# A change to a kernel

A Trainium2 kernel in Tile. Each change is traced through the code before it is run; then its result is given, and at the end why.

## The inputs

From the reference program:

~~~python
D_MODEL = 1024
BATCH = 1
SEQ = 512
DEPTH = 2
HEAD_DIM = 64
N_Q_HEADS = 8
N_KV_HEADS = 2
GQA_GROUP = N_Q_HEADS // N_KV_HEADS
WINDOW = 128
ROPE_THETA = 10000.0
RET_HEADS = 4
RET_QK_DIM = 128
RET_V_DIM = 2 * RET_QK_DIM
RET_CHUNK = 128
RET_THETA = 10000.0
D_FF = 4 * D_MODEL
EPS = 1e-6
ATT_Q = N_Q_HEADS * HEAD_DIM
ATT_KV = N_KV_HEADS * HEAD_DIM
RET_QK = RET_HEADS * RET_QK_DIM
RET_V = RET_HEADS * RET_V_DIM
SPLIT_SIZES = (ATT_Q, ATT_KV, ATT_KV, RET_QK, RET_QK, RET_V, RET_V, D_MODEL, D_MODEL)
W_IN = sum(SPLIT_SIZES)
SPLIT_POINTS = tuple(int(v) for v in np.cumsum(SPLIT_SIZES)[:-1])
kernel_name = "hybrid_swa_sink_retention_gated"
_drawn_inputs = setup_inputs
def setup_inputs(seed: int = 0) -> dict:
    key = jax.random.key(seed)
    ks = jax.random.split(key, 12)
    f32 = jnp.float32
    def nrm(k, shape, fan_in):
        return jax.random.normal(k, shape, f32) * (fan_in ** -0.5)
    return {
        "x": jax.random.normal(ks[0], (BATCH, SEQ, D_MODEL), f32),
        "g_mix": 1.0 + 0.05 * jax.random.normal(ks[1], (DEPTH, D_MODEL), f32),
        "w_in": nrm(ks[2], (DEPTH, D_MODEL, W_IN), D_MODEL),
        "sinks": 0.5 * jax.random.normal(ks[3], (DEPTH, N_Q_HEADS), f32),
        "w_a": nrm(ks[4], (DEPTH, ATT_Q, D_MODEL), ATT_Q),
        "w_b": nrm(ks[5], (DEPTH, RET_V, D_MODEL), RET_V),
        "w_out": nrm(ks[6], (DEPTH, D_MODEL, D_MODEL), D_MODEL),
        "g_mlp": 1.0 + 0.05 * jax.random.normal(ks[7], (DEPTH, D_MODEL), f32),
        "w_up": nrm(ks[8], (DEPTH, D_MODEL, D_FF), D_MODEL),
        "w_down": nrm(ks[9], (DEPTH, D_FF, D_MODEL), D_FF),
        "g_final": 1.0 + 0.05 * jax.random.normal(ks[10], (D_MODEL,), f32),
    }
def setup_inputs(seed=0):
    import zlib
    import numpy as np
    out = dict(_drawn_inputs(seed))
    spreads = {}
    factors = {'sinks': 7.584}
    for name, (base, spread) in spreads.items():
        noise = np.random.default_rng([zlib.crc32(name.encode()), seed]).standard_normal(out[name].shape)
        drawn = base * np.exp(spread * noise) if base else spread * noise
        out[name] = __import__('jax').numpy.asarray(drawn.astype(out[name].dtype))
    for name, factor in factors.items():
        out[name] = (out[name] * factor).astype(out[name].dtype)
    return out
~~~

## The kernel

This version passes the check below. Parts that the changes do not touch are left out, as marked.

~~~python
from contextlib import ExitStack
from functools import partial
import numpy as np
import concourse.bass as bass
import concourse.tile as tile
from concourse import mybir
from concourse._compat import with_exitstack
from concourse.masks import make_identity
F32 = mybir.dt.float32
F32R = mybir.dt.float32r
AF = mybir.ActivationFunctionType
ALU = mybir.AluOpType
AX = mybir.AxisListType
PSUM = bass.MemoryType.PSUM
P = 128
T = 512
D = 1024
KD = D // P
DEPTH = 2
NB = T // P
HEAD_DIM = 64
N_Q = 8
N_KV = 2
RET_HEADS = 4
RET_QK = 128
RET_V = 256
D_FF = 4096
EPS = 1e-6
MASKED = -3.0e38
O_Q = 0
O_K = O_Q + N_Q * HEAD_DIM
O_V = O_K + N_KV * HEAD_DIM
O_RQ = O_V + N_KV * HEAD_DIM
O_RK = O_RQ + RET_HEADS * RET_QK
O_RV = O_RK + RET_HEADS * RET_QK
O_RG = O_RV + RET_HEADS * RET_V
O_GA = O_RG + RET_HEADS * RET_V
O_GB = O_GA + D
N_IN = 46
UNIT = 1024
WARM = 10
PACE = 0.8
DEEP = 3
DELAY = 2
ASIDE = 48
FIRST_WIDE, LAST_WIDE = 6, 32
BETWEEN = (0, 2, 4, 5)
PARKED = ((("w_b", 0), ("w_b", 2), ("w_out", 6), ("w_up", 4), ("w_up", 6), ), (("w_b", 0), ("w_b", 2), ("w_out", 6), ("w_up", 4), ("w_up", 6), ))
PAIR_US, PLAIN_US = 2.45, 5.45
THREE = ()
BY_DMA = (
# ... lines 52 to 58 left out
H = T // 2
CROSSED = (0, 1, 4, 5, 2, 3, 6, 7)
def paired_rows(layer):
    return 6 if layer in THREE else 4
def unit_order(layer):
    def plain(name, *at):
        return [(name, i) for i in range(*at)]
    def pairs(src, *firsts):
        return [("pair", j, part, src) for j in firsts for part in range(4)]
# ... lines 68 to 82 left out
def mlp_sequence():
    seq = [("first", 0, 0), ("pair", 0, 2), ("pair", 0, 3)]
    for q in range(3):
        for i in range(4):
            seq += [("down", q, i), ("pair", q + 1, i)]
    return seq + [("last", 3, 0)]
def wide(chunk):
    return FIRST_WIDE <= chunk < LAST_WIDE
class Slots:
    def __init__(self, tiles):
        self.free = [[(t, i) for i in range(4)] for t in tiles]
    def one(self):
        part = [f for f in self.free if 0 < len(f) < 4]
        f = min(part, key=len) if part else next(f for f in self.free if f)
        return f.pop(0)
    def four(self):
        i = next(i for i, f in enumerate(self.free) if len(f) == 4)
        got, self.free[i] = self.free[i], []
        return got[0][0], got
    def give(self, *slots):
        for s in slots:
            own = [f for f in self.free if f and f[0][0] is s[0]]
            if own:
                own[0].append(s)
            else:
                next(f for f in self.free if not f).append(s)
def view(slot):
    return slot[0][:, slot[1], :]
@with_exitstack
def decoder(ctx, tc, xT, x_first, w_in, w_a, w_b, w_out, w_up, w_down, tables, decay, band, triangles, g_last, out):
    nc = tc.nc
    weights = {"w_in": w_in, "w_a": w_a, "w_b": w_b, "w_out": w_out, "w_up": w_up, "w_down": w_down}
    const = ctx.enter_context(tc.tile_pool(name="const", bufs=1))
    wpool = ctx.enter_context(tc.tile_pool(name="wpool", bufs=3))
    tmp = ctx.enter_context(tc.tile_pool(name="tmp", bufs=6))
    small = ctx.enter_context(tc.tile_pool(name="small", bufs=6))
    dram = ctx.enter_context(tc.tile_pool(name="dram", bufs=1, space=bass.MemoryType.DRAM))
    ps_mm = ctx.enter_context(tc.tile_pool(name="ps_mm", bufs=5, space=PSUM))
    ps_aux = ctx.enter_context(tc.tile_pool(name="ps_aux", bufs=3, space=PSUM))
    def f32(ap):
        return ap.bitcast(F32)
    def temp(name="t"):
        return tmp.tile([P, T], F32, tag="t", name=name)
    def big(name, dtype=F32):
        return tmp.tile([P, 2, T], dtype, tag="big", name=name, bufs=7)
    def bank(pool, name):
        return pool.tile([P, T], F32, tag=pool.name, name=name)
    n_gain, n_sink = 2 * DEPTH * KD, DEPTH * N_Q
    little_x = const.tile([P, P + KD * T], F32, name="x")
# ... lines 132 to 136 left out
    slots = Slots([const.tile([P, 4, T], F32R, name=f"r{i}") for i in range(14)])
    spill, aside = (dram.tile([P, KD, T], F32, name=n) for n in ("spill", "aside"))
    order = [(layer, *u) for layer in range(DEPTH) for u in unit_order(layer)]
    raws, parts, homes = {}, {}, []
    state = {"next": 0, "loaded": 0, "split": 0}
    def halves(i):
        return (slice(0, UNIT // 2), slice(UNIT // 2, UNIT)) if i < 3 else (slice(0, UNIT),)
    last_low = []
    def raw_tile():
        return wpool.tile([P, UNIT], F32, tag="raw", name="raw")
    x_next = [1]
    def load_x():
        k = x_next[0]
        x_next[0] += 1
        nc.sync.dma_start(x[:, k, :], xT[:, k, :])
    def load_until(n):
        while state["loaded"] < min(n, len(order)):
# ... lines 154 to 157 left out
            else:
                raws[i] = raw_tile()
                for at in halves(i):
                    queue = nc.scalar if i == 0 and at.start == 0 else nc.sync
                    load = queue.dma_start(raws[i][:, at], weights[name][layer, j][:, at]).ins
                    if queue is nc.sync:
# ... lines 164 to 166 left out
            state["loaded"] += 1
            if by_dma and by_dma[0][0] <= starts[i]:
                with tc.issue_after(last_load[0]):
                    add_up(*by_dma.pop(0)[1:])
    LEFT, RIGHT = slice(0, UNIT // 2), slice(UNIT // 2, UNIT)
    made = [(layer, *at) for layer, own in enumerate(PARKED) for at in own] + [(layer, *at) for _, layer, at in BY_DMA]
    park = {at: dram.tile([P, 4, T], F32, name="sums_%d_%s_%d" % at) for at in made}
    def is_parked(i):
        return order[i][1] == "pair" and (order[i][0], order[i][4], order[i][2]) in park
    starts, last_load = [0.0], []
    for u in order:
        starts.append(starts[-1] + (PAIR_US if u[1] == "pair" else PLAIN_US))
    by_dma = list(BY_DMA)
    def add_up(layer, at):
        src, j = at
        one, two = (weights[src][layer, j + a] for a in range(2))
        s = [park[layer, src, j][:, n, :] for n in range(4)]
        nc.sync.dma_start(s[0], two[:, RIGHT])
        nc.sync.dma_start(s[2], two[:, RIGHT])
        nc.gpsimd.dma_start(s[0], two[:, LEFT], accum_op=ALU.add)
        nc.gpsimd.dma_start(s[2], one[:, LEFT], accum_op=ALU.add)
        nc.gpsimd.dma_start(s[1], s[0])
        nc.gpsimd.dma_start(s[1], one[:, LEFT], accum_op=ALU.add)
        nc.gpsimd.dma_start(s[3], s[1])
        nc.gpsimd.dma_start(s[3], one[:, RIGHT], accum_op=ALU.add)
    def load_part(i):
        layer, _, j, part, src = order[i]
        one, two = (weights[src][layer, j + a] for a in range(2))
        if is_parked(i):
            sums = park[layer, src, j]
            raws[i] = raw_tile()
            sides = ((one[:, LEFT], sums[:, 0, :]), (sums[:, 1, :], one[:, RIGHT]), (sums[:, 2, :], sums[:, 3, :]), (two[:, LEFT],))
            for side, part_of in zip((LEFT, RIGHT), sides[part]):
                last_load[:] = [nc.sync.dma_start(raws[i][:, side], part_of).ins]
            return
# ... lines 202 to 206 left out
        elif part == 1:
            raws[i] = big("raw2").rearrange("p a t -> p (a t)")
            nc.sync.dma_start(raws[i][:, RIGHT], one[:, RIGHT])
    def raws_ahead(layer, src, j):
        two = [big("ahead").rearrange("p a t -> p (a t)") for _ in range(2)]
        for b, w in enumerate(two):
            nc.sync.dma_start(w, weights[src][layer, j + b])
        return two
    def sums_ahead(at, two):
        w1, w2 = two
        s1 = temp("ahead1")
        nc.vector.tensor_tensor(s1, w2[:, RIGHT], w2[:, LEFT], ALU.add)
        nc.vector.tensor_tensor(w2[:, RIGHT], w1[:, LEFT], w2[:, RIGHT], ALU.add)
        nc.vector.tensor_tensor(w1[:, LEFT], s1, w1[:, LEFT], ALU.add)
        nc.vector.tensor_tensor(w1[:, RIGHT], w1[:, RIGHT], w1[:, LEFT], ALU.add)
        for n, part in enumerate((s1, w1[:, LEFT], w2[:, RIGHT], w1[:, RIGHT])):
            nc.sync.dma_start(park[at][:, n, :], part)
    def add_part(i):
# ... lines 225 to 231 left out
        elif part == 2:
            raws[i] = big("raw3").rearrange("p a t -> p (a t)")
            w1, w2, z2 = raws[i - 2], raws[i + 1], raws[i - 1]
            nc.vector.tensor_tensor(raws[i][:, LEFT], w1[:, LEFT], w2[:, RIGHT], ALU.add)
            nc.vector.tensor_tensor(raws[i][:, RIGHT], z2[:, RIGHT], z2[:, LEFT], ALU.add)
    def split_until(n):
        while state["split"] < min(n, len(order)):
            i = state["split"]
            load_until(i + 3)
            paired = order[i][1] == "pair"
            if paired and not is_parked(i):
                add_part(i)
            raw = raws[i]
            if homes and i >= len(order) - len(homes):
                home = homes[len(order) - 1 - i]
                hi, lo = (home[:, 2 * a : 2 * a + 2, :].rearrange("p a t -> p (a t)") for a in range(2))
            else:
                first = (ASIDE, ASIDE) if paired else (0, 0)
                if paired and order[i][4] == "w_up" and wide(order[i][2]):
                    first = (ASIDE, 0)
                hi, lo = (
                    wpool.tile([P, UNIT + P], F32R, tag=n, name=n)[:, a : a + UNIT] for n, a in zip(("hi", "lo"), first)
                )
            for at in (LEFT,) if paired and order[i][3] == 3 else halves(i):
                if i == 0 and at.start == 0:
                    nc.vector.tensor_copy(hi[:, at], raw[:, at])
                else:
                    nc.scalar.activation(hi[:, at], raw[:, at], AF.Copy)
                last_low[:] = [nc.vector.tensor_tensor(lo[:, at], raw[:, at], f32(hi[:, at]), ALU.subtract).ins]
            raws.pop(i - 3 if paired and not is_parked(i) else i, None)
            parts[i] = (hi, lo)
            state["split"] += 1
    def unit(name, layer):
        i = state["next"]
        assert order[i][:2] == (layer, name), (order[i], layer, name)
        state["next"] += 1
        split_until(i + 3)
        return parts.pop(i)
# ... lines 270 to 272 left out
    ones = const.tile([P, P], F32R, name="ones")
# ... lines 274 to 277 left out
    for _ in range(WARM):
        nc.tensor.matmul(warm.rearrange("p (a b) -> p a b", b=P), ones, ones.unsqueeze(1).broadcast_to([P, 4, P]), start=True, stop=True)
    mask = const.tile([P, 2 * P], F32, name="mask")
    nc.sync.dma_start(mask, band)
    nc.sync.dma_start(keep, triangles)
    ident = const.tile([P, P], F32, name="ident")
# ... lines 284 to 289 left out
    def products(ps, pairs, start, stop, resume=False):
        n = len(pairs)
        for i, ((ah, al), (bh, bl)) in enumerate(pairs):
            more = {"skip_group_check": True} if resume else {}
            nc.tensor.matmul(ps, ah, bh, start=start and i == 0, stop=False, **more)
            nc.tensor.matmul(ps, ah, bl, start=False, stop=False, **more)
            nc.tensor.matmul(ps, al, bh, start=False, stop=stop and i == n - 1, **more)
    def split(hi, lo, src, scale=None):
        if scale is None:
            nc.scalar.activation(hi, src, AF.Copy)
            nc.vector.tensor_tensor(lo, src, f32(hi), ALU.subtract)
        else:
            nc.scalar.activation(hi, src, AF.Copy, scale=scale)
            nc.vector.scalar_tensor_tensor(lo, src, scale, f32(hi), ALU.mult, ALU.subtract)
    xs, x_homes = [], []
    def new_input():
        x_homes[:] = [slots.four() for _ in range(KD // 2)]
        xs[:] = [(x_homes[k // 2][0][:, k % 2, :], x_homes[k // 2][0][:, 2 + k % 2, :]) for k in range(KD)]
    def old_input():
        for t in x_homes:
            slots.give(*t[1])
    background = []
    credit = [0.0]
    def advance(rate=1.0):
        credit[0] += rate
        while credit[0] >= 1.0:
            credit[0] -= 1.0
            while background:
                try:
                    next(background[0])
                    break
                except StopIteration:
                    background.pop(0)
    def drain():
        while background:
            advance()
    def chunk(name, layer, moving, evacuate, rate=1.0):
        hi, lo = unit(name, layer)
        n = len(moving)
        ps = bank(ps_mm, "mm")
        pairs = [((hi[:, k * P : (k + 1) * P], lo[:, k * P : (k + 1) * P]), moving[k]) for k in range(n)]
        advance(rate)
        products(ps, pairs[: n // 2], True, False)
        advance(rate)
        products(ps, pairs[n // 2 :], False, True)
        evacuate(ps)
    def group(name, layer, moving, evacuates, meanwhile=None):
        banks = [bank(ps_mm, "mm") for _ in range(4)]
        for u in range(4):
            hi, lo = unit(name, layer)
            for j in range(2):
                k = 2 * u + j
                for c, ps in enumerate(banks):
                    cols = slice(j * T + c * P, j * T + (c + 1) * P)
                    products(ps, [((hi[:, cols], lo[:, cols]), moving[k])], k == 0, k == KD - 1)
            if meanwhile and u in meanwhile:
                meanwhile[u]()
        return [partial(evacuate, ps) for ps, evacuate in zip(banks, evacuates)]
    def all_of(steps):
        for step in steps:
            step()
    def two_chunks(name, layer, moving, evacuates):
        banks = [bank(ps_mm, "mm") for _ in range(2)]
        for u in range(2):
            hi, lo = unit(name, layer)
            for j in range(4):
                k = 4 * u + j
                for c, ps in enumerate(banks):
                    cols = slice((2 * j + c) * P, (2 * j + c + 1) * P)
                    products(ps, [((hi[:, cols], lo[:, cols]), moving[k])], k == 0, k == KD - 1)
        for ps, evacuate in zip(banks, evacuates):
            evacuate(ps)
    def square_sum(acc, src, first):
        if first:
            nc.scalar.activation(acc, src, AF.Square)
        else:
            sq = temp("sq")
            nc.scalar.activation(sq, src, AF.Square)
            nc.vector.tensor_tensor(acc, acc, sq, ALU.add)
    def sum_parts(acc, folded=True):
        sh = tmp.tile([P, T], F32R, tag="sh", name="sh", bufs=1)
        if folded:
            upper, lower = slice(0, P // 2), slice(P // 2, P)
            rest = temp("rest")[upper, :]
            nc.scalar.activation(rest, acc[lower, :], AF.Copy)
            nc.vector.tensor_tensor(rest, rest, acc[upper, :], ALU.add)
            split(sh[upper, :], sh[lower, :], rest)
            return [sh]
        sl = tmp.tile([P, T], F32R, tag="sl", name="sl", bufs=1)
        split(sh, sl, acc)
        return [sh, sl]
    def inverse_rms_apart(both, n, dest):
        ps = bank(ps_aux, "ssq")
        for i, part in enumerate(both):
            nc.tensor.matmul(ps, ones, part, start=i == 0, stop=i == len(both) - 1)
        own = temp("own")[:, :P]
        for b in range(NB):
            rows, cols = slice(32 * b, 32 * b + 32), slice(b * P, (b + 1) * P)
            nc.scalar.activation(own[rows, :], ps[rows, cols], AF.Sqrt, bias=eps[rows, :], scale=1.0 / n)
        nc.vector.reciprocal(own, own)
        row = dram.tile([NB, P], F32, tag="row", name="row", bufs=2)
        nc.sync.dma_start(row, own[0 : P : P // NB, :])
        nc.sync.dma_start(dest, row.rearrange("b t -> (b t)").unsqueeze(0).broadcast_to([P, T]))
    def inverse_rms_halved(both, n, dest):
        ps = bank(ps_aux, "ssq")
        for i, part in enumerate(both):
            nc.tensor.matmul(ps, ones, part, start=i == 0, stop=i == len(both) - 1)
        own = temp("own")[:, : T // 2]
        sides = [(slice(a * P // 2, (a + 1) * P // 2), slice(a * T // 2, (a + 1) * T // 2)) for a in range(2)]
        for rows, cols in sides:
            nc.scalar.activation(own[rows, :], ps[rows, cols], AF.Sqrt, bias=eps[rows, :], scale=1.0 / n)
        nc.vector.reciprocal(own, own)
        for rows, cols in sides:
            for there, _ in sides:
                nc.scalar.activation(dest[there, cols], own[rows, :], AF.Copy)
    def inverse_rms(both, n, dest):
        ps = bank(ps_aux, "ssq")
        for i, part in enumerate(both):
            nc.tensor.matmul(ps, ones, part, start=i == 0, stop=i == len(both) - 1)
        nc.scalar.activation(dest, ps, AF.Sqrt, bias=eps, scale=1.0 / n)
        nc.vector.reciprocal(dest, dest)
    acc_of = {}
    def scaled_input(k, which):
        split(*xs[k], x[:, k, :], gain[:, which * KD + k : which * KD + k + 1])
    def squared_input(k, which):
        if k == 0:
            acc_of[which] = tmp.tile([P, T], F32, tag="acc", name="acc", bufs=1)
        square_sum(acc_of[which], x[:, k, :], k == 0)
    class Rms:
        def __init__(self, which, folded):
            self.which, self.folded = which, folded
        def prepare(self):
            self.parts = sum_parts(acc_of.pop(self.which), self.folded)
        def finish(self):
            self.value = tmp.tile([P, T], F32, tag="rstd", name="rstd", bufs=2)
            (inverse_rms if self.folded else inverse_rms_halved)(self.parts, D, self.value)
    def end(layer, uT):
        homes.extend(slots.four()[0] for _ in range(4))
        gains = [temp("gains") for _ in range(2)]
        for f in range(2):
            nc.sync.dma_start(gains[f], g_last[:, f * T : (f + 1) * T])
        two = [big("x0") for _ in range(2)]
        x0 = [two[b // 2][:, b % 2, :] for b in range(NB)]
        sums = [small.tile([P, 8], F32, tag="st", name="st") for _ in range(NB)]
        def turned(f, b, at=slice(0, T)):
            pt = bank(ps_aux, "xT")[:, : at.stop - at.start]
            for i, c in enumerate(range(at.start // P, at.stop // P)):
                nc.tensor.transpose(pt[:, i * P : (i + 1) * P], x[:, 4 * f + c, b * P : (b + 1) * P], ident)
            return pt
        def multiply(ps, k, b, weights, start, stop, resume=False, at=slice(0, T)):
            hi, lo = weights
            cols, rows = slice((k % 2) * T + at.start, (k % 2) * T + at.stop), slice(b * P, (b + 1) * P)
            products(ps, [(tuple(m[:, rows] for m in uT[k]), (hi[:, cols], lo[:, cols]))], start, stop, resume)
# ... lines 443 to 445 left out
        for u in range(4):
            weights = unit("w_down", layer)
            split_until(state["next"] + 2 + u)
            for j in range(2):
                k = 2 * u + j
                for b, ps in enumerate(banks):
                    multiply(ps, k, b, weights, k == 0, k == KD - 1)
        H = T // 2
        steps = [(b, at) for b in range(NB) for at in ((slice(0, T),) if b < NB - 1 else (slice(0, H), slice(H, T)))]
        def seeded(b, at):
            ps = bank(ps_mm, "mm")[:, : at.stop - at.start]
            nc.scalar.activation(ps, turned(1, b, at), AF.Copy)
            return ps
# ... lines 459 to 466 left out
        for i, (b, at) in enumerate(steps):
# ... lines 468 to 490 left out
    def layer_body(layer):
        g_mix, g_mlp = 2 * layer, 2 * layer + 1
        rms_mix, rms_mlp = Rms(g_mix, True), Rms(g_mlp, False)
        def rstd():
            return rms_mix.value
        def forms_home():
            t = slots.four()
            form = t[0].rearrange("p a (b t) -> p (a b) t", t=H).rearrange("p (j k s) t -> p j k s t", k=2, s=2)
            return t, form
        def sum_input(by_form, b, ks):
            (b11, b12), (b21, b22) = ((t[:, :, :H], t[:, :, H:]) for t in b)
            f = [big("sums").rearrange("p a (b t) -> p (a b) t", t=H) for _ in range(2)]
            t1, t2, t3, t4 = f[0][:, 0:2, :], f[0][:, 2:4, :], f[1][:, 0:2, :], f[1][:, 2:4, :]
            def parts_of_forms(j):
                t = by_form[2 * (j // 2) + ks // 2]
                return [t[:, :, :, s, :] for s in range(2)]
            nc.vector.tensor_tensor(t1, b12, b11, ALU.subtract)
            nc.vector.tensor_tensor(t2, b22, t1, ALU.subtract)
            split(*parts_of_forms(0), f[0].rearrange("p (j k) t -> p j k t", k=2), -1.0)
            nc.vector.tensor_tensor(t3, b22, b12, ALU.subtract)
            nc.vector.tensor_tensor(t4, t2, b21, ALU.subtract)
            split(*parts_of_forms(2), f[1].rearrange("p (j k) t -> p j k t", k=2))
        def scaled_pair(ks, which):
            b = [big("xg") for _ in range(2)]
            for part, g in ((0, ks), (1, ks + 4)):
                for i in range(2):
                    col = which * KD + g + i
                    nc.scalar.activation(b[part][:, i, :], x[:, g + i, :], AF.Copy, scale=gain[:, col : col + 1])
            return b
        def form_of(by_form):
            return lambda j: [by_form[2 * (j // 2) + k // 2][:, j % 2, k % 2, :, :] for k in range(4)]
        def block(half, tokens):
            at = slice(tokens * H, tokens * H + H)
            return [x_homes[k // 2][0][:, k % 2 :: 2, at] for k in range(4 * half, 4 * half + 4)]
        FIRST, SECOND = slice(0, H), slice(H, T)
        def narrow_pair(pool, step, form, block, put):
            def multiply(ps, weights, left, moving, start=True):
                hi, lo = weights
                cols = [slice((0 if left else 4 * P) + k * P, (0 if left else 4 * P) + (k + 1) * P) for k in range(4)]
                pairs = [((hi[:, c], lo[:, c]), m if isinstance(m, tuple) else (m[:, 0, :], m[:, 1, :])) for c, m in zip(cols, moving)]
                products(ps, pairs, start, True, not start)
            b, a, e = (bank(pool, "mm")[:, :H] for _ in range(3))
            eu, z = temp("eu"), big("z")
            part = unit("pair", layer)
            multiply(a, part, True, block(0, 0))
# ... lines 536 to 558 left out
        def scaled_tables(i):
            raw, t = big("rawtab"), big("tab")
            nc.sync.dma_start(raw, tables[:, 2 * i : 2 * i + 2, :])
            nc.vector.tensor_tensor(t, raw, rstd().unsqueeze(1).broadcast_to([P, 2, T]), ALU.mult)
            return [t[:, j, :] for j in range(2)]
        def rotate(ps, tabs, early=False):
            a, b = temp("rot"), temp("rot2")
            nc.scalar.activation(b[0:64, :], ps[64:128, :], AF.Copy)
            nc.scalar.activation(b[64:128, :], ps[0:64, :], AF.Copy)
            if early:
                nc.scalar.activation(a, ps, AF.Copy)
            nc.vector.tensor_tensor(a, a if early else ps, tabs[0], ALU.mult)
            nc.vector.tensor_tensor(b, b, tabs[1], ALU.mult)
            nc.vector.tensor_tensor(a, a, b, ALU.add)
            return a
# ... lines 574 to 581 left out
        rcol = small.tile([P, NB], F32, tag="rcol", name="rcol", bufs=2)
        def stats():
            rms_mix.finish()
            attn_tabs.extend(scaled_tables(0))
        def squares():
            for k in range(KD):
                squared_input(k, g_mix)
        def stats_first():
            rms_mix.prepare()
            stats()
        def rstd_columns():
            for b in range(NB):
                own = temp("sm")[:, :P]
                nc.vector.tensor_tensor_reduce(
                    own, rstd()[:, b * P : (b + 1) * P], ident, 1.0, 0.0, ALU.mult, ALU.add, rcol[:, b : b + 1]
                )
        def beside(g, stack, src):
            for s in range(2):
                own, other = 64 * s + 32 * g, 64 * s + 32 - 32 * g
                nc.sync.dma_start(f32(stack)[other : other + 32, :], f32(src)[own : own + 32, :])
        def put_k(ps):
            r = rotate(ps, attn_tabs, layer == 0)
            lo = big("klo")[:, 0, :]
            for g in range(N_KV):
                nc.scalar.activation(kh[g], r, AF.Copy)
            nc.vector.tensor_tensor(lo, r, f32(kh[0]), ALU.subtract)
            for g in range(N_KV):
                nc.vector.tensor_scalar(kl[g], lo, half[:, g : g + 1], None, ALU.mult)
                beside(g, kh[g], kh[g])
        def put_v(ps):
            r = big("v")[:, 0, :]
            if layer == 0:
                nc.scalar.activation(r, ps, AF.Copy)
            nc.vector.tensor_tensor(r, r if layer == 0 else ps, rstd(), ALU.mult)
            v_box.append(r)
        def turn_v():
            r = v_box.pop()
            pt = bank(ps_aux, "vT")
            for b in range(NB):
                nc.tensor.transpose(pt[:, b * P : (b + 1) * P], r[:, b * P : (b + 1) * P], ident)
            for g in range(N_KV):
                own, other = slice(64 * g, 64 * g + 64), slice(64 - 64 * g, 128 - 64 * g)
                src = pt.rearrange("p (b e) -> p b e", e=P)[:, :, own]
                both = v_both[g].rearrange("p (b e) -> p b e", e=P)
                high = v_high[g].rearrange("p (b e) -> p b e", e=P)
                split(both[:, :, own], both[:, :, other], src)
                nc.scalar.activation(high[:, :, own], src, AF.Copy)
        qlo = []
        def put_q(c):
            def put(ps):
                r = rotate(ps, attn_tabs, layer == 0 and c < 2)
                if c % 2 == 0:
                    qlo[:] = [big("qlo")]
                lo = qlo[0][:, c % 2, :]
                for g in range(N_KV):
                    nc.scalar.activation(q_s[g][:, c, :], r, AF.Copy)
                nc.vector.tensor_tensor(lo, r, f32(q_s[0][:, c, :]), ALU.subtract)
                for g in range(N_KV):
                    beside(g, q_s[g][:, c, :], lo)
            return put
# ... lines 642 to 653 left out
        def attention():
# ... lines 655 to 676 left out
            def weighted(n):
                at = slice(n * P, (n + 1) * P)
                both = big("whole")
                rest, whole = both[:, 0, :], both[:, 1, :]
                for g in range(N_KV):
                    own, other = slice(64 * g, 64 * g + 64), slice(64 - 64 * g, 128 - 64 * g)
# ... lines 683 to 690 left out
                    nc.scalar.activation(rest[own, :], po[other, :], AF.Copy)
                    nc.vector.tensor_tensor(whole[own, :], po[own, :], rest[own, :], ALU.add)
                split(a_h[:, :, at], a_l[:, :, at], whole.rearrange("p (c q) -> p c q", q=P))
            for n in range(NB):
                w = P if n == 0 else 2 * P
                keys = slice(0, P) if n == 0 else slice((n - 1) * P, (n + 1) * P)
                at = slice(n * P, (n + 1) * P)
                for c in range(4):
# ... lines 699 to 709 left out
                    if c % 2 == 0:
                        two = big("sm")
                    sm = two[:, c % 2, :]
                    if n == 0:
# ... lines 714 to 718 left out
                    st = small.tile([P, 8], F32, tag="st", name="st")
# ... lines 720 to 742 left out
                    nc.vector.tensor_tensor(s3[:, :, :P], s3[:, :, :P], factors, ALU.mult)
                    if ready and c == 1 + DELAY:
                        weighted(ready.pop())
                    if c % 2 == 1:
                        pend.append((n, c - 1, two))
                    if c % 2 == 1 and len(pend) > 1:
                        done = pend.pop(0)
                        transposed(*done)
                        if done[1] == 2:
                            ready.append(done[0])
                    yield
            while pend:
# ... lines 755 to 760 left out
        last_exp = []
        background.append(attention())
        def gate(dest):
            def put(ps):
                nc.vector.tensor_tensor(dest, ps, rstd(), ALU.mult)
                nc.scalar.activation(dest, dest, AF.Sigmoid)
            return put
        mixed = [x[:, c, :] for c in range(KD)]
        def put_gate(c):
            def put(ps):
                nc.vector.tensor_tensor(mixed[c], ps, rstd(), ALU.mult)
            return put
# ... lines 773 to 776 left out
        def put_ret(box, h):
            def put(ps):
                if not ret_tabs:
                    ret_tabs.extend(scaled_tables(1))
                hi, lo = slots.one(), slots.one()
                split(view(hi), view(lo), rotate(ps, ret_tabs))
                box[h] = (hi, lo)
            return put
        def qk(h, rate=1.0, between=lambda: None):
            chunk("w_in", layer, xs, put_ret(rk, h), rate)
            between()
            chunk("w_in", layer, xs, put_ret(rq, h), rate)
# ... lines 789 to 809 left out
        def put_rg(i):
            def put(ps):
                if i % 2 == 0:
                    two = rg_tiles[i // 2] = big("z")
                    rg[i], rg_next[i + 1] = two[:, 0, :], two[:, 1, :]
                else:
                    rg[i] = rg_next.pop(i)
                nc.vector.tensor_tensor(rg[i], ps, rstd(), ALU.mult)
                if i >= 4:
                    silu(i)
            return put
        def silu(i):
            nc.scalar.activation(rg[i], rg[i], AF.Silu)
        ret = {}
        def at(both, part, j):
            if j == NB - 1:
                return view(both[0][2])[:, T // 2 + part * P : T // 2 + (part + 1) * P]
            return view(both[part][j])[:, : T - j * P]
        class Head:
            def __init__(self, h):
                self.h = h
            def scores(self, js):
                h = self.h
                if js[0] == 0:
                    self.dm = tmp.tile([P, T], F32, tag="acc", name="dm", bufs=1)
# ... lines 835 to 837 left out
                for j in js:
# ... lines 839 to 842 left out
                    (tile_h, at_h), (tile_l, at_l) = rq[h]
                    if j == NB - 1 and tile_h is tile_l and at_l > at_h:
                        both = tile_h[:, at_h : at_l + 1 : at_l - at_h, j * P :]
                        nc.tensor.matmul(ps[:, : 2 * P], kh_[:, rows], both, start=True, stop=True)
# ... lines 847 to 860 left out
            def outputs(self, e):
# ... lines 862 to 873 left out
                if e == 0:
                    self.both = big("rr")
                r = self.both[:, e, :]
                nc.scalar.activation(r, ps, AF.Copy)
# ... lines 878 to 880 left out
                nc.scalar.activation(q, r, AF.Square)
                self.rr.append(r)
                self.sq.append(q)
                if e == 1:
                    slots.give(*self.s[0], *self.s[1])
# ... lines 886 to 890 left out
            def norm(self):
                self.inv = temp("inv")
                (inverse_rms if self.h == 3 else inverse_rms_apart)(self.parts, RET_V, self.inv)
            def finish(self):
                h = self.h
                for e in range(2):
                    z = rg.pop(2 * h + e)
                    nc.vector.tensor_tensor(z, z, self.inv, ALU.mult)
                    nc.vector.tensor_tensor(z, self.rr[e], z, ALU.mult)
                    hi, lo = slots.one(), slots.one()
                    split(view(hi), view(lo), z)
                    ret[2 * h + e] = (hi, lo)
        def retention(pair):
# ... lines 904 to 929 left out
            for i in (pair, pair + 2):
                homes_r[i] = forms_home()
                by_form_r[i] = homes_r[i][1]
            sum_input(by_form_r, [rg_tiles[2 * pair], rg_tiles[2 * pair + 1]], 2 * pair)
        homes_r, by_form_r = [None] * 4, [None] * 4
        qk(0, PACE)
# ... lines 936 to 938 left out
        def load_ahead():
            if to_load:
                to_sum.append((to_load[0], raws_ahead(*to_load.pop(0))))
        load_ahead()
        load_ahead()
# ... lines 944 to 950 left out
        def ahead():
            if to_sum:
                with tc.issue_after(last_low[0]):
                    sums_ahead(*to_sum.pop(0))
            load_ahead()
# ... lines 956 to 958 left out
        for u in range(4):
            hi, lo = unit("w_a", layer)
            for j in range(2):
# ... lines 962 to 964 left out
                for k in range(4):
                    cols = slice(k * 256 + j * P, k * 256 + (j + 1) * P)
                    pairs.append(((hi[:, cols], lo[:, cols]), aT[k]))
                products(ps, pairs, True, True)
                nc.vector.tensor_tensor(mixed[c], mixed[c], ps, ALU.mult)
            if u != 2:
                ahead()
        for t in a_t:
            slots.give(*t[1])
        background.append(retention(0))
        qk(2)
        qk(3)
        values(1)
        drain()
        background.append(retention(1))
        for i in range(4, 8):
            chunk("w_in", layer, xs, put_rg(i), 1.25)
        gates, gate_tiles, fresh = [], [], []
        def put_aside(c):
            def put(ps):
                if c % 2 == 0:
                    fresh[:] = [big("gb")]
                gate(fresh[0][:, c % 2, :])(ps)
                if c % 2:
                    nc.sync.dma_start(aside[:, c - 1 : c + 1, :], fresh[0])
            return put
# ... lines 991 to 994 left out
        def gate_tile():
            c = len(gates)
            two = big("gate")
            nc.sync.dma_start(two, aside[:, c : c + 2, :])
            gate_tiles.append(two)
            gates.extend(two[:, j, :] for j in range(2))
        ms = {}
        def split_mixed(c, m):
            hi, lo = slots.one(), slots.one()
            split(view(hi), view(lo), m)
            ms[CROSSED[c]] = (hi, lo)
        def put_mixed(c):
            def put(ps):
                m = gates[c]
                nc.vector.tensor_tensor(m, ps, m, ALU.mult)
                nc.vector.tensor_tensor(m, m, mixed[CROSSED[c]], ALU.add)
                split_mixed(c, m)
            return put
        rT = [tuple(view(s) for s in ret[k]) for k in range(KD)]
        delayed = []
        def delayed_step():
            turn = iter(range(6))
            def step(ins):
                now = next(turn)
                if now in (2, 4) and delayed:
                    with tc.issue_after(ins):
                        delayed.pop(0)()
            return step
        def mixed_pair(c):
            gate_tile()
            two, own = gate_tiles[c // 2], CROSSED[c]
            def put(i, at, src, z, sign=1.0):
                if sign < 0:
                    return nc.vector.scalar_tensor_tensor(two[:, i, at], src, sign, two[:, i, at], ALU.mult, ALU.mult)
                return nc.vector.tensor_tensor(two[:, i, at], two[:, i, at], src, ALU.mult)
            narrow_pair(ps_aux if c == 0 else ps_mm, delayed_step(), form_of(by_form_r), block_r, put)
            nc.vector.tensor_tensor(two, two, x[:, own : own + 2, :], ALU.add)
            delayed.extend(partial(split_mixed, c + i, gates[c + i]) for i in range(2))
        def block_r(half, tokens):
            at = slice(tokens * H, tokens * H + H)
            return [tuple(m[:, at] for m in rT[CROSSED[k]]) for k in range(4 * half, 4 * half + 4)]
        for c in (0, 2):
            mixed_pair(c)
        homes_m = [forms_home(), None, forms_home(), None]
        by_form_m = [h and h[1] for h in homes_m]
        delayed.append(partial(sum_input, by_form_m, gate_tiles[:2], 0))
        if layer in THREE:
            mixed_pair(4)
        all_of(delayed)
        delayed.clear()
        for t, _ in homes_r:
# ... lines 1046 to 1053 left out
        by_form_m[:] = [h[1] for h in homes_m]
        sum_input(by_form_m, gate_tiles[2:], 2)
        source = xT if layer == 0 else spill
        for c in range(KD):
            nc.sync.dma_start(x[:, c, :], source[:, c, :])
        new_input()
        def next_input(c):
            scaled_input(c, g_mlp)
            squared_input(c, g_mlp)
        def put_x(c):
            def put(ps):
                nc.vector.tensor_tensor(x[:, c, :], x[:, c, :], ps, ALU.add)
                delayed.append(partial(next_input, c))
            return put
        def add_to_x(c):
            def put(i, at, src, z, sign=1.0):
                own = x[:, c + i, at] if isinstance(i, int) else x[:, c : c + 2, at]
                return nc.vector.tensor_tensor(own, own, src, ALU.add if sign > 0 else ALU.subtract)
            return put
        mT = [tuple(view(s) for s in ms[k]) for k in range(KD)]
        def block_m(half, tokens):
            at = slice(tokens * H, tokens * H + H)
            return [tuple(m[:, at] for m in mT[k]) for k in range(4 * half, 4 * half + 4)]
# ... lines 1077 to 1084 left out
        for t, _ in homes_m:
            slots.give(*t[1])
        def positive(i, at, src, z, sign=1.0):
            factor = rms_mlp.value[:, at]
            if not isinstance(i, int):
                factor = factor.unsqueeze(1).broadcast_to([P, 2, H])
            return nc.vector.scalar_tensor_tensor(z[:, i, at], src, 0.0, factor, ALU.max if sign > 0 else ALU.min, ALU.mult)
        homes_x = [forms_home() for _ in range(4)]
        by_form = [h[1] for h in homes_x]
        form = form_of(by_form)
        up = [[] for _ in range(4)]
        up_tiles = [[] for _ in range(4)]
        up_slots = [[] for _ in range(4)]
        def put_up(ps):
            t = temp("up")
            nc.vector.scalar_tensor_tensor(t, ps, 0.0, rms_mlp.value, ALU.max, ALU.mult)
            nc.scalar.activation(t, t, AF.Square)
            hi, lo = slots.one(), slots.one()
            split(view(hi), view(lo), t)
            up[0].append((view(hi), view(lo)))
            up_slots[0].extend((hi, lo))
        def up_home():
            if any(len(f) == 4 for f in slots.free):
                t, own = slots.four()
                return t[:, 0:2, :], t[:, 2:4, :], own
            return big("uhi", F32R), big("ulo", F32R), []
        def wide_pair(first, close, pool, step):
            def multiply(ps, weights, left, moving, start=True):
                hi, lo = weights
                more = {} if start else {"skip_group_check": True}
                both = ps.rearrange("p (s t) -> p s t", t=H)
                for k, m in enumerate(moving):
                    c = slice((0 if left else 4 * P) + k * P, (0 if left else 4 * P) + (k + 1) * P)
                    nc.tensor.matmul(both, hi[:, c], m, start=start and k == 0, stop=False, **more)
                    nc.tensor.matmul(ps[:, :H], lo[:, c], m[:, 0, :], start=False, stop=k == 3 and start, **more)
            def total(dest, ps, other, sign):
                if sign < 0:
                    nc.vector.scalar_tensor_tensor(dest, ps, sign, other, ALU.mult, ALU.subtract)
                else:
                    nc.vector.tensor_tensor(dest, ps, other, ALU.add)
            def join(dest, ps, sign=1.0):
                side = temp("side")[:, :H]
                nc.scalar.activation(side, ps[:, H:], AF.Copy)
                total(dest, ps[:, :H], side, sign)
            def join_copied(dest, ps, u, sign=1.0):
                nc.vector.tensor_tensor(u[:, :H], u[:, :H], u[:, H:], ALU.add)
                nc.vector.tensor_tensor(u[:, :H], u[:, :H], ps[:, H:], ALU.add)
                total(dest, ps[:, :H], u[:, :H], sign)
            b, a, e = (bank(pool, "mm") for _ in range(3))
            eu, bu, z = temp("eu"), temp("bu"), big("z")
            part = unit("pair", layer)
            multiply(a, part, True, block(0, 0))
            if first:
                nc.tensor.matmul(b, part[0][:, :P], xs[0][0], start=True, stop=True)
            ins = nc.vector.tensor_copy(b, a).ins if close else nc.scalar.activation(b, a, AF.Copy).ins
            step(ins)
            multiply(e, part, False, form(0))
            ins = nc.scalar.activation(eu, e, AF.Copy).ins
            step(ins)
            part = unit("pair", layer)
            multiply(b, part, True, form(1), False)
            ins = nc.scalar.activation(bu, b, AF.Copy).ins
            step(ins)
            multiply(a, part, False, block(1, 0), False)
            join(z[:, 0, :H], a)
            step(ins)
            part = unit("pair", layer)
            multiply(b, part, True, form(2), False)
            join_copied(z[:, 1, H:], b, eu, -1.0)
            step(ins)
            multiply(e, part, False, block(1, 1), False)
            join_copied(z[:, 0, H:], e, bu)
            step(ins)
            part = unit("pair", layer)
            multiply(b, part, True, form(3), False)
            for half in (1, 0):
                at = slice(half * H, half * H + H)
                if half == 0:
                    join(z[:, 1, at], b, -1.0)
                factor = rms_mlp.value[:, at].unsqueeze(1).broadcast_to([P, 2, H])
                nc.vector.scalar_tensor_tensor(z[:, :, at], z[:, :, at], 0.0, factor, ALU.max, ALU.mult)
            return z
        def pair(q, i, late):
            c = 8 * q + 2 * i
            pool = ps_aux if i % 2 == 0 else ps_mm
            turn = iter(range(7))
            def step(ins):
                now = next(turn)
                while late and now == BETWEEN[4 - len(late)]:
                    with tc.issue_after(ins), tc.issue_after(last_low[0]):
                        late.pop(0)()
            z = wide_pair(c == FIRST_WIDE + 2, i == 0 and q > 1, pool, step) if wide(c) else narrow_pair(pool, step, form, block, positive)
            all_of(late)
            late.clear()
            hi, lo, own = up_home()
            up_tiles[q].append((hi, lo))
            for i in range(2):
                nc.scalar.activation(z[:, i, :], z[:, i, :], AF.Square)
                split(hi[:, i, :], lo[:, i, :], z[:, i, :])
                up[q].append((hi[:, i, :], lo[:, i, :]))
            up_slots[q].extend(own)
        def put_down(c, last=False):
            def put(ps):
                nc.vector.tensor_tensor(x[:, c, :], x[:, c, :], ps, ALU.add)
                if last:
                    scaled_input(c, g_mix + 2)
                    squared_input(c, g_mix + 2)
                    nc.sync.dma_start(spill[:, c, :], x[:, c, :])
            return put
        def first_hooks():
            def at1():
                rms_mlp.finish()
                sum_input(by_form, scaled_pair(2, g_mlp), 2)
            return {0: lambda: (rms_mlp.prepare(), sum_input(by_form, scaled_pair(0, g_mlp), 0)), 1: at1}
        def last_quarter(q):
            new_input()
            homes_u = [forms_home() for _ in range(4)]
            by_form_u = [h[1] for h in homes_u]
            def block_u(half, tokens):
                at = slice(tokens * H, tokens * H + H)
                return [tuple(m[:, at] for m in up[q][k]) for k in range(4 * half, 4 * half + 4)]
            def sum_up(ks):
                whole = [big("up") for _ in range(2)]
                for z, (hi, lo) in zip(whole, up_tiles[q][ks // 2 :: 2]):
                    nc.vector.tensor_tensor(z, f32(hi), f32(lo), ALU.add)
                sum_input(by_form_u, whole, ks)
            def close(c):
                scaled_input(c, g_mix + 2)
                squared_input(c, g_mix + 2)
                nc.sync.dma_start(spill[:, c, :], x[:, c, :])
            waiting = []
            def spread():
                turn = iter(range(6))
                def step(ins):
                    if next(turn) in (1, 2, 4) and waiting:
                        with tc.issue_after(ins):
                            waiting.pop(0)()
                return step
            evacuates = [put_down(c) for c in range(4)]
            all_of(group("w_down", layer, up[q], evacuates, {0: partial(sum_up, 0), 1: partial(sum_up, 2)}))
            waiting.extend(partial(close, c) for c in range(4))
            for c in (4, 6):
                narrow_pair(ps_aux if c == 4 else ps_mm, spread(), form_of(by_form_u), block_u, add_to_x(c))
                waiting.extend(partial(close, c + i) for i in range(2))
            all_of(waiting)
            slots.give(*up_slots[q])
            for t, _ in homes_u:
                slots.give(*t[1])
        for what, q, i in mlp_sequence():
            if what == "first":
                late = group("w_up", layer, xs, [put_up] * 4, first_hooks())
            elif what == "pair":
                pair(q, i, late)
                if (q, i) == (3, 3):
                    old_input()
                    for t, _ in homes_x:
                        slots.give(*t[1])
            elif what == "down":
                two_chunks("w_down", layer, up[q], [put_down(2 * i), put_down(2 * i + 1)])
                if i == 3:
                    slots.give(*up_slots[q])
            elif layer == DEPTH - 1:
                end(layer, up[q])
            else:
                last_quarter(q)
    new_input()
    scaled_input(0, 0)
    split_until(1)
    for u in (2, 3):
        for k in (2 * u - 3, 2 * u - 2):
            scaled_input(k, 0)
        split_until(u)
    for k in range(5, KD):
        scaled_input(k, 0)
    for layer in range(DEPTH):
        layer_body(layer)
def _by_chunk(w, cols):
    return w[:, cols].reshape(-1, P, len(cols)).transpose(1, 0, 2)
def _units_group(w, cols):
    t = _by_chunk(w, cols)
    return [t[:, 2 * u : 2 * u + 2].reshape(P, UNIT) for u in range(4)]
def _units_twos(w):
    units = []
    for i in range(0, w.shape[1], 2 * P):
        t = _by_chunk(w, np.arange(i, i + 2 * P))
        units += [t[:, 4 * u : 4 * u + 4].reshape(P, UNIT) for u in range(2)]
    return units
def _units_chunks(w, cols):
    n = UNIT // (w.shape[0] // P)
    return [_by_chunk(w, cols[i : i + n]).reshape(P, UNIT) for i in range(0, len(cols), n)]
# ... lines 1275 to 1282 left out
    def pairs(o, h):
        return np.concatenate([o + h * RET_QK + 2 * r(64) + s for s in range(2)])
    def qk(h):
        return _units_chunks(w, pairs(O_RK, h)) + _units_chunks(w, pairs(O_RQ, h))
# ... lines 1287 to 1298 left out
def _crossed(cols):
    return cols.reshape(KD, P)[list(CROSSED)].reshape(-1)
def _swapped(u):
    return np.concatenate([u[:, UNIT // 2 :], u[:, : UNIT // 2]], 1)
def _out_units(w):
    r = np.arange
    units = _units_twos(w[_crossed(r(D))][:, : 2 * P])
    return units + [_swapped(u) if i % 2 else u for i, u in enumerate(_units_chunks(w, 2 * P + r(D - 2 * P)))]
def _ret_units(w, layer):
    cols, n = _crossed(np.arange(D)), paired_rows(layer) * P
    paired = _units_chunks(w[cols], cols[:n])
    return [_swapped(u) if i % 2 else u for i, u in enumerate(paired)] + _units_chunks(w, cols[n:])
def _up_units(w):
    units = _units_group(w, np.arange(T))
    for i, u in enumerate(_units_chunks(w, np.arange(T, D_FF))):
        units.append(np.concatenate([u[:, UNIT // 2 :], u[:, : UNIT // 2]], 1) if i % 2 else u)
    return units
def _down_units(w, last):
    units = []
    for q in range(4):
        rows = w[q * D : (q + 1) * D]
        if q < 3:
            units += _units_twos(rows)
        elif last:
            units += _units_group(rows, np.arange(T)) + _units_group(rows, T + np.arange(T))
        else:
            units += _half_grouped(rows)
    return units
def _half_grouped(w):
    r = np.arange
    paired = _units_chunks(w, T + r(T))
    return _units_group(w, r(T)) + [_swapped(u) if i % 2 else u for i, u in enumerate(paired)]
def _stack(w, of):
    return np.ascontiguousarray(np.stack([np.stack(of(m)) for m in w]))
def _tables():
# ... lines 1334 to 1336 left out
    ang = pos[None, :] * np.tile(inv, 4)[:, None]
    sign = np.where(np.arange(P) < 64, f(-1), f(1))[:, None]
    steps = np.append(np.arange(63, dtype=f) * (f(1) / f(63)), f(1))
    theta = f(1.0) / np.power(10000.0, steps.astype(np.float64)).astype(f)
    ang_r = pos[None, :] * np.tile(theta, 2)[:, None]
# ... lines 1342 to 1348 left out
    before = np.arange(P)[None, :] < np.arange(P)[:, None]
# ... lines 1350 to 1375 left out
def kernel(**inputs):
# ... lines 1377 to 1380 left out
    args = {
        n: nc.dram_tensor(f"{n}_in", a.shape, mybir.dt.from_np(a.dtype), kind="ExternalInput").ap()
        for n, a in arrays.items()
    }
    out = nc.dram_tensor("y_out", (T, D), F32, kind="ExternalOutput").ap()
# ... lines 1386 to 1391 left out
~~~

## The check

Each version is built for the chip and then run in the instruction-level simulator with its race detector on. The run must end, and the outputs must be finite and agree with the reference within bounds. A version can fail by a data race, a semaphore race, a deadlock, NaN or inf, wrong values, a read of memory that it has not written, or a refusal by the build. The simulator fills memory that was never written with NaN and refuses most reads of bytes that still belong to an earlier tile. Tile gives a tile its slot at its first write; tiles of one tag take their slots in the order in which the code first writes them, while other ready work may be reordered; a deadlock over slots is found when the kernel is built.

## Change 1, to the kernel above

~~~diff
--- before.py
+++ after.py
@@ -1177,7 +1177,7 @@
             all_of(late)
             late.clear()
             hi, lo, own = up_home()
-            up_tiles[q].append((hi, lo))
+            up_tiles[q].append((hi, lo, z))
             for i in range(2):
                 nc.scalar.activation(z[:, i, :], z[:, i, :], AF.Square)
                 split(hi[:, i, :], lo[:, i, :], z[:, i, :])
@@ -1204,10 +1204,10 @@
                 at = slice(tokens * H, tokens * H + H)
                 return [tuple(m[:, at] for m in up[q][k]) for k in range(4 * half, 4 * half + 4)]
             def sum_up(ks):
-                whole = [big("up") for _ in range(2)]
-                for z, (hi, lo) in zip(whole, up_tiles[q][ks // 2 :: 2]):
-                    nc.vector.tensor_tensor(z, f32(hi), f32(lo), ALU.add)
-                sum_input(by_form_u, whole, ks)
+                early, (_, _, late) = up_tiles[q][ks // 2 :: 2]
+                whole = big("up")
+                nc.vector.tensor_tensor(whole, f32(early[0]), f32(early[1]), ALU.add)
+                sum_input(by_form_u, [whole, late], ks)
             def close(c):
                 scaled_input(c, g_mix + 2)
                 squared_input(c, g_mix + 2)
@@ -1216,7 +1216,7 @@
             def spread():
                 turn = iter(range(6))
                 def step(ins):
-                    if next(turn) in (1, 2, 4) and waiting:
+                    if next(turn) in (2, 4) and waiting:
                         with tc.issue_after(ins):
                             waiting.pop(0)()
                 return step
~~~

### Trace

1. Hunks in order.
 - `pair`: the tuple in `up_tiles[q]` gains `z`, a [P, 2, T] F32 tile of tag "big" (bufs=7).
 - `sum_up`: only the first of two blocks is rebuilt from hi+lo into one "big" tile `whole`; the second operand of `sum_input` is the stored `z`.
 - `spread`: steps (1, 2, 4) become (2, 4), so fewer `close(c)` calls fall inside each narrow pair.

2. Indices. `mlp_sequence` yields ("pair", q+1, i) for i=0..3 up to q=2, so `up_tiles[3]` has four entries, in order i=0,1,2,3. For ks=0, `[0::2]` gives entries 0 and 2; for ks=2, `[1::2]` gives 1 and 3. The unpacking `early, (_, _, late)` gets exactly two, and `early[0]`, `early[1]` are hi and lo. The other printed reader of `up_tiles` is none; `end` receives `up[q]`. Only layer 0 reaches `last_quarter`.

3. Does `z` hold the wanted value? Pairs (3,2) and (3,3) have c=28 and 30, both below LAST_WIDE=32, so `wide_pair` fills z[:, 0] and z[:, 1] over both halves through the `join` calls and the `ALU.max` scaling. `pair` then runs `activation(z[:, i, :], z[:, i, :], AF.Square)` and `split(hi, lo, z)`. The lo is z minus hi, so the old hi+lo equals z up to rounding. Nothing writes z after the split. `sum_input` slices `t[:, :, :H]` and only reads, as VectorE SBUF operands in F32. Value, shape and legality agree.

4. Does the longer life of z32 and z33 exhaust the seven "big" slots? First the r tiles: 14, of which xs takes 4 and `homes_x` 4, leaving 6 if all earlier ones are returned (some gives are left out). up[0] uses 4; (1,0), (1,1) take 2; (1,2) falls to big uhi/ulo; after the give, (1,3) takes 1, leaving 3 free. (2,0) to (2,2) take 3; three come back; (2,3) takes 1, leaving 2. (3,0), (3,1) take those; (3,2) falls to big uhi/ulo; (3,3) gets a tile after the give. So uhi and ulo live on into `last_quarter`.

5. Peak at `sum_up(0)`: uhi, ulo, z32, z33, whole, f[0], f[1] = 7, against 6 before. At `sum_up(2)`: uhi, ulo, z33, whole, two f = 6, as before (two wholes then).

6. Could raw tiles add to it? `load_part`'s part 0 is left out, as is BY_DMA. `unit` at group step u=0 splits to i+2, loading to i+4, which is part 0 of the first w_down pair; u=1 loads part 1 (`big("raw2")` if unparked). One big in part 0 would have given the old code uhi, ulo, raw1, raw2 and four at `sum_up(2)` = 8, with raw releases later in code order, which the passing version excludes under this slot count. With none there, the new counts are 7 and at most 7. If step 4 overcounts and uhi/ulo are in r tiles, two raws plus z32, z33, whole, f, f is 7, and the second sum is 7 with raw2. Each fits.

7. During pair (3,3), z32 is also held: uhi, ulo, z32 and at most four raws make 7, before z33. Then z33 needs a raw's release. `unit` for part 1 splits through part 3 before z's first write in code, and those splits wait on hi/lo buffers freed by earlier matmuls, not on z33. No cycle appears.

8. After `sum_up(0)`, the slots of z32, whole and f return once `split` of f[1] is done; ScalarE and VectorE are strict FIFO by the Trainium skill's TensorE page, and no earlier instruction there needs `sum_up(2)`. Tile orders the reuse.

9. `spread`. waiting begins with closes 0..3. Old: three in pair 4, three in pair 6. New: 0,1 in pair 4, then 4,5 appended; 2,3 in pair 6; 6,7 appended; `all_of(waiting)` runs 4..7. Each runs once, still in order, so `squared_input(0)` creates acc first. `add_to_x(6)` writes x chunks 6,7 before their closes. The spill DMA reads x, and Tile tracks later writes to x. `issue_after(ins)` adds edges only behind an earlier ins; the later placement makes no cycle.

10. Weighing: the riskiest access is `sum_input(by_form_u, [whole, late], ks)` with late held across pair (3,3); its data is closed by the in-place Square, its slots by `bufs=7`, exactly filled. A residual deadlock chance lies in left-out loading lines. The forecast is a pass.

Verdict before the run: it passes the check (chance of passing: 80 in 100).

### Result

The version passed the check.

## Why change 1 passed

A near version deadlocked:

~~~text
DeadlockException: Deadlock detected!
Tile sums_6444 (needed by I-6449, InstTensorTensor from kernel.py::510) is waiting for a slot of tag 'big' of pool 'tmp' (bufs=7); all of that tag's slots are held by sums_6443, uhi_6226, ulo_6227, z_5774, z_5950, z_6126, z_6304.
Tile hi_6600 (needed by I-6602, InstActivation from kernel.py::259) is waiting for a slot of tag 'hi' (without tag= or offset=, a tile's tag is its name) of pool 'wpool' (bufs=3); all of that tag's slots are held by hi_6497, hi_6527, hi_6567.
[cut]
~~~

From that version to this one:

~~~diff
--- before.py
+++ after.py
@@ -1178,5 +1178,5 @@
             late.clear()
             hi, lo, own = up_home()
-            up_tiles[q].append(z)
+            up_tiles[q].append((hi, lo, z))
             for i in range(2):
                 nc.scalar.activation(z[:, i, :], z[:, i, :], AF.Square)
@@ -1205,5 +1205,8 @@
                 return [tuple(m[:, at] for m in up[q][k]) for k in range(4 * half, 4 * half + 4)]
             def sum_up(ks):
-                sum_input(by_form_u, up_tiles[q][ks // 2 :: 2], ks)
+                early, (_, _, late) = up_tiles[q][ks // 2 :: 2]
+                whole = big("up")
+                nc.vector.tensor_tensor(whole, f32(early[0]), f32(early[1]), ALU.add)
+                sum_input(by_form_u, [whole, late], ks)
             def close(c):
                 scaled_input(c, g_mix + 2)
~~~

The tightest place is the seven "big" slots while the first `sum_up` runs. The near version passed `up_tiles[q][ks // 2 :: 2]` straight to `sum_input`, so all four `z` tiles of the last quarter had to live until their sums. Its message lists them as `z_5774, z_5950, z_6126, z_6304`, beside `uhi_6226, ulo_6227` and the first sum tile. That is seven, and `sums_6444`, the second tile of `f` in `sum_input`, is an eighth. The held `z` tiles for the second sum cannot go before the first sum finishes, so the build stops.

This version keeps only entries 2 and 3 as `late` and rebuilds entries 0 and 1 with `nc.vector.tensor_tensor(whole, f32(early[0]), f32(early[1]), ALU.add)`. Keeping `z` in the tuple does not hold its slot: the early ones have no accessor after `split`. At the first sum the live tiles are `uhi`, `ulo`, two `z`, `whole` and two of `f`: seven of seven. At the second they are six. The values agree because `hi` and `lo` were split from `z`. The deciding rule is that a tag has `bufs` slots, each held until the tile's last accessor; the message shows it.

On a chip. No chip run of this version is shown, and a pass in the simulator leaves that open.

The trace in hindsight. The forecast was right. Step 5 decided it: seven at the first sum, six at the second, both recounted and correct. The near version's message settles step 4: `uhi_6226` and `ulo_6227` do sit in "big", so the other case weighed in step 6 does not arise. No raw tile stands among the listed holders either. Steps 6 and 7 rested on `load_part`, whose lines are partly left out, and on the left-out `BY_DMA`. Step 9's placement of closes rested on the step calls inside `narrow_pair`, also partly left out. The pass settles the remaining slot doubt for the build.

To carry over. When a change keeps a tile alive for later reuse in place of rebuilding it, count every tile of that tag live at the tightest point, including the temporaries of the consumer, against `bufs`. Count a tile until its last accessor, not for as long as a Python list names it.
